# A change to a kernel

A Trainium2 kernel in raw Bass. Each change is traced through the code before it is run; then its result is given, and at the end why.

## The inputs

From the reference program:

~~~python
D_MODEL = 1024
BATCH = 1
SEQ = 256
DEPTH = 2
N_A = DEPTH // 2
N_B = DEPTH - N_A
CONV_W = 3
N_HEADS = 8
HEAD_DIM = D_MODEL // N_HEADS
BLOCK = 256
TOPK = 3
Q_CHUNK = 32
ROT_DIM = HEAD_DIM // 4
ROPE_THETA = 500000.0
MEM_LEN = 256
MEM_HEADS = 4
MEM_HEAD_DIM = D_MODEL // MEM_HEADS
D_FF = ((8 * D_MODEL + 3 * 256 - 1) // (3 * 256)) * 256
EPS = 1e-6
DEPTH_2 = 1
DN_HEADS = 8
DN_HEAD_DIM = 128
DN_WIDTH = DN_HEADS * DN_HEAD_DIM
CONV_K = 5
CHUNK = 64
MLA_HEADS = 8
Q_LORA = 512
KV_LORA = 256
NOPE_DIM = 128
ROPE_DIM = 64
V_DIM = 128
QK_DIM = NOPE_DIM + ROPE_DIM
MLA_WIDTH = MLA_HEADS * V_DIM
ROPE_THETA_2 = 10000.0
Q_BLOCK = 128
N_EXPERTS = 16
CAPACITY_FACTOR = 2
D_EXPERT = 1024
N_BRANCHES = 2
N_MOD = 6
IN_SPLITS = (3 * DN_WIDTH,
             DN_WIDTH,
             2 * DN_HEADS,
             2 * DN_HEADS,
             Q_LORA,
             KV_LORA,
             ROPE_DIM,
             N_BRANCHES * D_MODEL)
N_IN = sum(IN_SPLITS)
def setup_inputs(seed=0):
    out = dict(first_inputs(seed))
    for name, value in second_inputs(seed + 1).items():
        if name != "x":
            out[name + "_2"] = value
    return out
def setup_inputs(seed=0):
    import zlib
    import numpy as np
    out = dict(_drawn_inputs(seed))
    spreads = {}
    factors = {'norm_mem': 8.0,
     'norm_memkv': 8.0,
     'norm_ffn': 3.278,
     'norm_final': 2.714,
     'kv_norm': 8.0,
     'b_mod_2': 4.165,
     'g_mix_2': 5.612,
     'a_log_2': 2.745,
     'dn_o_gain_2': 8.0,
     'q_gain_2': 8.0,
     'w_uq_2': 3.131,
     'kv_gain_2': 8.0,
     'g_ffn_2': 5.005}
    for name, (base, spread) in spreads.items():
        noise = np.random.default_rng([zlib.crc32(name.encode()), seed]).standard_normal(out[name].shape)
        drawn = base * np.exp(spread * noise) if base else spread * noise
        out[name] = __import__('jax').numpy.asarray(drawn.astype(out[name].dtype))
    for name, factor in factors.items():
        out[name] = (out[name] * factor).astype(out[name].dtype)
    return out
~~~

## The kernel

This version passes the check below. Parts that the changes do not touch are left out, as marked.

~~~python
import math
import concourse.bass as bass
import numpy as np
from concourse import mybir
ALU = mybir.AluOpType
ACT = mybir.ActivationFunctionType
F32 = mybir.dt.float32
F32R = mybir.dt.float32r
I32 = mybir.dt.int32
AX_X = mybir.AxisListType.X
P = 128
EPS = 1e-6
# ... lines 13 to 17 left out
SEQ = 256
D = 1024
KT = D // P
# ... lines 21 to 23 left out
ROT = 32
# ... lines 25 to 28 left out
CH = 64
# ... lines 30 to 38 left out
class Queue:
# ... lines 40 to 42 left out
    def do(self, fn, *after):
        self.n += 1
        def run(e):
            for sem, value in after:
                e.wait_ge(sem, value)
            fn(e).then_inc(self.sem, 1)
        self.ops.append(run)
        return (self.sem, self.n)
    def raw(self, fn):
        self.ops.append(fn)
class Chain:
    def __init__(self, e, sem, base):
        self.e, self.sem, self.base, self.k = e, sem, base, 0
# ... lines 56 to 64 left out
def build(nc, A, out):
    sbuf_at = {}
    top = [0]
    def place(name, shape, dt, offset=None):
        size = 4 * int(np.prod(shape[1:]))
        if offset is None:
            offset = top[0]
            top[0] += (size + 31) // 32 * 32
        sbuf_at[name] = offset
        return nc.alloc_sbuf_tensor_at(name, list(shape), dt, offset=BASE + offset)
    BASE = (nc.sbuf_base + 63) // 64 * 64
    S = {n: nc.alloc_semaphore(n) for n in (
        "pe_done", "act_done", "dve_done", "pool_done", "sp_done",
        "pe_chain", "act_chain", "dve_chain", "pool_chain",
        "hi_ready", "lo_ready", "chunk_used", "act_evac", "dve_evac")}
    raw_in = [nc.alloc_semaphore(f"raw_in{s}") for s in range(RING)]
# ... lines 81 to 88 left out
    raw = [place(f"w_raw{s}", [P, CHUNK_W], F32) for s in range(RING)]
    whi = [place(f"w_hi{s}", [P, CHUNK_W], F32R) for s in range(RING)]
    wlo = [place(f"w_lo{s}", [P, CHUNK_W], F32R, offset=sbuf_at[f"w_raw{s}"]) for s in range(RING)]
    side = [place(f"w_mod{s}", [P, 2, D], F32) for s in range(RING)]
    ident = place("ident", [P, P], F32)
    ones = place("ones", [P, P], F32)
    vcol = place("vcol", [P, 256], F32)
# ... lines 96 to 102 stand in the diff
    h_hi = place("h_hi", [P, KT, SEQ], F32R)
    h_lo = place("h_lo", [P, KT, SEQ], F32R)
    xn = place("xn", [P, TT, D], F32)
    a_hi = place("a_hi", [P, FT, SEQ], F32R)
    a_lo = place("a_lo", [P, FT, SEQ], F32R)
    invf = place("invf", [P, 2], F32)
    F0 = top[0]
    class Stream:
        n = 0
        evac_a = 4
# ... lines 113 to 115 left out
    st = Stream()
    def all_used():
        return (S["chunk_used"], RING + st.n)
    def act_evacs():
        return (S["act_evac"], st.evac_a)
# ... lines 121 to 123 left out
    def finish(rows_done, rows):
        stored = nc.alloc_semaphore("stored")
        waits = [all_used(), dve_evacs(), act_evacs(), (S["pool_done"], pool.n)]
# ... lines 127 to 135 left out
        with nc.Block() as block:
            for engine, queue in ((block.tensor, pe), (block.scalar, act), (block.vector, dve),
                                  (block.gpsimd, pool), (block.sync, sp)):
                def run(e, queue=queue):
                    for op in queue.ops:
                        op(e)
                engine(run)
# ... lines 143 to 161 left out
    def load_chunks(n, source, base, beside=None):
        def run(e):
            def one(c, u):
                slot = (base + u) % RING
                m = base + c
                e.wait_ge(S["chunk_used"], m + 1)
                for dst, src in halves(source(c, raw[slot])):
                    e.dma_start(dst, src).then_inc(raw_in[slot], 16)
                if beside and c in beside:
                    beside[c](e)
            if beside:
                for c in range(n):
                    one(c, c % RING)
            else:
                loop(e, n, one)
# ... lines 177 to 195 left out
    def gemm(n, source, pe_chunk, act_chunk=None, dve_chunk=None, ready=(), act_ready=(),
             dve_ready=(), follow=AHEAD, act_links=0, dve_links=0, banks_of=None, width=CHUNK_W,
             bank0=None, beside=None):
        base = st.n
# ... lines 200 to 204 left out
        st.bank = (b0 + n) % RING
# ... lines 206 to 210 left out
        def run_pe(e):
            for sem, value in ready:
# ... lines 213 to 235 left out
        def runner(split, chunk, waits, sem, evbase, links, chain):
            def run(e):
                def one(c, u):
                    splits(e, c, u, split)
                    if chunk is not None:
                        if isinstance(c, int) and c == 0:
                            for s_, v_ in waits:
                                e.wait_ge(s_, v_)
                        e.wait_ge(S["chunk_used"], RING + base + c + 1)
                        ch = Chain(e, chain[0], chain[1] + c * links)
                        chunk(e, c, (u + b0) % RING, ch).then_inc(sem, 1)
                        assert ch.k == links, (ch.k, links)
                if chunk is not None and n >= 2 * RING:
                    for s_, v_ in waits:
                        e.wait_ge(s_, v_)
                loop(e, n, one)
# ... lines 252 to 263 left out
    def chunk_in_parts(source, parts, bk=None, act_chunk=None, dve_chunk=None, act_ready=(), dve_ready=(), dve_links=0, by_dve=False, split_at=0, beside=None, apart=False):
        base, ea, ev, slot = st.n, st.evac_a, st.evac_v, st.n % RING
# ... lines 266 to 270 left out
        st.bank = (bk + 1) % RING
# ... lines 272 to 286 left out
        def run_act(e):
# ... lines 288 to 291 left out
            if ins is not None:
                ins.then_inc(S["act_evac"], 1)
# ... lines 294 to 319 left out
    def cols(W, width=256, first=0):
        K = W.shape[0]
        v = W.rearrange("(k p) n -> p k n", p=P)
        k = K // P
        def source(c, slot):
            return [(slot[:, 0:k * width].rearrange("p (k n) -> p k n", k=k),
                     v[:, :, bass.ds(c * width + first, width)])]
        return source
    def fm_chunk(bh, bl, width=256, kts=KT):
        fs = width // P
        def chunk(e, c, u, slot):
            by_tile = st.tiles is not None
            for f, k in ([(f, k) for k in range(kts) for f in range(fs)] if by_tile else
                         [(f, k) for f in range(fs) for k in range(kts)]):
                dst = G[u][:, f * SEQ:(f + 1) * SEQ]
                if f == 0:
                    wait_tile(e, k)
                begin = k == 0 and (f == 0 or not by_tile)
                end = k == kts - 1 and (f == fs - 1 or not by_tile)
                lo, hi_ = k * width + f * P, k * width + (f + 1) * P
                e.matmul(dst, whi[slot][:, lo:hi_], bh[:, k, :], start=begin, stop=False)
                e.matmul(dst, whi[slot][:, lo:hi_], bl[:, k, :], start=False, stop=False)
                ins = e.matmul(dst, wlo[slot][:, lo:hi_], bh[:, k, :], start=False, stop=end)
            return ins
        return chunk
    def tm_chunk(bh, bl, width=256, kts=KT):
        def chunk(e, c, u, slot):
            for t in range(TT):
                dst = G[u][:, t * width:(t + 1) * width]
                for k in range(kts):
                    if t == 0:
                        wait_tile(e, k)
                    xs = slice(t * P, (t + 1) * P)
                    w0, w1 = whi[slot][:, k * width:(k + 1) * width], wlo[slot][:, k * width:(k + 1) * width]
                    e.matmul(dst, bh[:, k, xs], w0, start=(k == 0), stop=False)
                    e.matmul(dst, bh[:, k, xs], w1, start=False, stop=False)
                    ins = e.matmul(dst, bl[:, k, xs], w0, start=False, stop=(k == kts - 1))
            return ins
        return chunk
    def fm_part(bh, bl, f, ks=range(KT), width=256):
# ... lines 360 to 368 left out
    def tm_part(bh, bl, t, ks=range(KT), width=256):
# ... lines 370 to 390 left out
    def copy_fm(dst):
        flat = dst.rearrange("p k t -> p (k t)")
        return lambda e, c, u, ch: e.activation(flat[:, bass.ds(c * BANK, BANK)], G[u][:, :], ACT.Copy)
    def copy_tm(dst, width=256, first=0):
        return lambda e, c, u, ch: e.activation(
            dst[:, :, bass.ds(first + c * width, width)],
            G[u][:, 0:TT * width].rearrange("p (t n) -> p t n", t=TT), ACT.Copy)
    def add_tm(dst, width=256):
        def chunk(e, c, u, ch):
            d = dst[:, :, bass.ds(c * width, width)]
            return e.tensor_tensor(d, d, G[u][:, :].rearrange("p (t n) -> p t n", t=TT), ALU.add)
        return chunk
# ... lines 403 to 406 left out
    for n_, k_ in VROWS:
# ... lines 408 to 413 left out
    misc = nc.alloc_semaphore("vectors_in")
    mix_in = nc.alloc_semaphore("first_gain_in")
    x_in = nc.alloc_semaphore("x_in")
    pos_in = nc.alloc_semaphore("positions_in")
    ang = place("ang", [P, 4, SEQ], F32, offset=sbuf_at["a_hi"] + 16384)
    pos_f = place("pos_f", [P, 2, SEQ], F32, offset=sbuf_at["a_hi"] + 20480)
    angles = place("angles", [P, 4, SEQ], F32, offset=sbuf_at["a_lo"] + 16384)
# ... lines 421 to 425 left out
    def load_vectors(e):
        for n_, k_ in VROWS[1:]:
# ... lines 428 to 432 left out
        e.dma_start(vrow[0:48, 2, :], A["b_mod_2"].rearrange("a (k p) -> (a k) p", p=P)).then_inc(misc, 16)
        e.dma_start(invf[:, :], A["inv_freq"]).then_inc(pos_in, 16)
        for j, nm in enumerate(("positions", "positions_2")):
            e.dma_start(pos_i[:, j, :], A[nm].broadcast_to((P, SEQ))).then_inc(pos_in, 16)
    MISC = (misc, 16 * (len(VROWS) + 1))
    t_ones = pool.do(lambda e: e.memset(ones[:, :], 1.0))
    t_nh = pool.do(lambda e: e.memset(neg_half[:, :], -0.5))
# ... lines 440 to 446 stand in the diff
        for fill, base in ((-1.0, -(n_ // 2)), (1.0, n_ // 2)):
            t = pool.do(lambda e, fill=fill, base=base: e.affine_select(
# ... lines 449 to 456 stand in the diff
    for n_ in range(4):
        dve.raw(lambda e, n_=n_: e.memset(small[:, 179 + n_:180 + n_], 0.0).then_inc(S["act_evac"], 1))
        dve.raw(lambda e, n_=n_: e.memset(small[:, 168 + n_:169 + n_], 0.0).then_inc(S["dve_evac"], 1))
        dve.raw(lambda e, n_=n_: e.memset(small[:, 172 + n_:173 + n_], 0.0).then_inc(S["lo_ready"], 1))
    xfree = {0: None, 1: None, 2: None, 3: None}
    def w5col(w, k):
        return vcol[:, 128 + w * 24 + k:129 + w * 24 + k]
    slot_of = {"n": 0}
    def rstd_rows(src, ready, width, half=None, by_act=False):
# ... lines 466 to 468 left out
        a_ = dve.do(lambda e: e.tensor_tensor_reduce(
            out=xn[:, 0, 0:width], in0=src[:, 0, :], in1=src[:, 0, :], scale=1.0, scalar=0.0,
            op0=ALU.mult, op1=ALU.add, accum_out=ss[:, 0:1]), *ready)
        b_ = act.do(lambda e: e.activation(xn[:, 1, 0:width], src[:, 1, :], ACT.Square,
                                           accum_out=ss[:, 1:2]), *(half or ready))
# ... lines 474 to 484 left out
    def norm_rows(src, ready, half=None, by_act=False):
        rs, t = rstd_rows(src, ready, D, half, by_act)
        t0 = dve.do(lambda e: e.tensor_scalar(xn[:, 0, :], src[:, 0, :], rs[:, 0:1], None, ALU.mult), t)
        t1 = act.do(lambda e: e.activation(xn[:, 1, :], src[:, 1, :], ACT.Copy, scale=rs[:, 1:2]), t)
        return [t0, t1]
    def turn_rows(src, ready, by_pair=None):
        toks = []
        for j in range(KT // 2):
            w = list(ready) + (by_pair[j] if by_pair else []) + [t_id] + ([xfree[j]] if xfree[j] else [])
# ... lines 494 to 502 left out
    def split_features(toks, gain, free, into=None, behind=None):
        tls = []
        to_hi, to_lo = into or (h_hi, h_lo)
        for j in range(KT // 2):
            tp = toks[j]
            pair = [(2 * j + kk, X[j][:, kk * SEQ:(kk + 1) * SEQ]) for kk in range(2)]
            for k, xj in pair:
                th = act.do(lambda e, k=k, xj=xj: e.activation(to_hi[:, k, :], xj, ACT.Copy, scale=gain(k)),
# ... lines 511 to 545 left out
    def norm_to_features(src, ready, gain, free, vector=None):
# ... lines 547 to 551 left out
    def attention(heads, kts, scale, score, v, pbuf, ptbuf, ready, causal=None, free=(), vector=None, beside=None, behind=None, ahead=None):
# ... lines 553 to 613 left out
        def values(h, tc):
# ... lines 615 to 624 left out
            th = act.do(lambda e: e.activation(a_hi[:, h * kts:(h + 1) * kts, :], o3, ACT.Copy), tok, *free)
# ... lines 626 to 631 left out
        ts = scores(0)
        tp = softmax(0, ts)
        for h in range(heads):
            if h + 1 < heads:
                ts = scores(h + 1)
# ... lines 637 to 656 left out
    xn_rope = place("xn_rope", [P, KT, SEQ], F32, offset=sbuf_at["xn"])
    qT = place("qT", [P, KT, SEQ], F32, offset=F0)
    kT = place("kT", [P, KT, SEQ], F32, offset=F0 + 8192)
# ... lines 660 to 673 left out
    MW = D // 4
# ... lines 675 to 680 left out
    mod_used = nc.alloc_semaphore("mod_used")
    side_in = [nc.alloc_semaphore(f"mod_in{s}") for s in range(RING)]
# ... lines 683 to 685 left out
    def mod_load(v_, j):
        n_ = MOD_ORDER.index(v_)
        def load(e):
            if n_:
                e.wait_ge(mod_used, 4 * (n_ - 1) + j + 1)
            e.dma_start(side[j][:, :, :], A["w_mod_2"][0].rearrange("(k p) n -> p k n", p=P)
                        [:, 2 * j:2 * j + 2, v_ * D:(v_ + 1) * D]).then_inc(side_in[j], 16)
        return load
    def modulate(v_, j):
        n_ = MOD_ORDER.index(v_)
# ... lines 696 to 715 left out
    mem_in = nc.alloc_semaphore("mem_in")
# ... lines 717 to 724 left out
    def unread_identity(n):
        def run(e):
            e.wait_ge(*t_id)
            for _ in range(n):
                e.matmul(G[2][:, 0:P], ident[:, :], ident[:, :], start=True, stop=True)
# ... lines 730 to 738 left out
    th = split_features(turned, lambda k: col("norm_mix", k), [t_gain])
# ... lines 740 to 753 left out
    t_ang = t
    W = A["conv_w_in"][0]
    def copy_bc(first):
        return lambda e, c, u, ch: e.activation(bc_flat[:, (first + c) * BANK:(first + c + 1) * BANK], G[u][:, :], ACT.Copy)
    gemm(4, cols(W), fm_chunk(h_hi, h_lo), act_chunk=copy_bc(0), ready=[th])
# ... lines 759 to 761 left out
    pe.do(lambda e: e.transpose(V0[:, 0:V1], vrow[0:V1, 0, :], ident[0:V1, 0:V1]), MISC, (mix_in, 16), t_id, xfree[0])
# ... lines 763 to 769 left out
    mem_rows = norm_rows(mem, [(mem_in, 16), th], by_act=True)
    gemm(4, cols(W, first=D), fm_chunk(h_hi, h_lo), act_chunk=copy_bc(4))
    t_bc = act_evacs()
    def conv_chunk(e, c, u, ch):
        k0 = 2 * c
        z2 = zT[:, k0:k0 + 2, CONV1 - 1:PADZ]
        ch.link(e.tensor_tensor(z2, G[u][:, :].rearrange("p (k t) -> p k t", k=2), cT[:, k0:k0 + 2, :], ALU.mult))
        for w in range(CONV1):
            for k in (k0, k0 + 1):
# ... lines 779 to 785 left out
                ch.link_but_one(ins, last=(w, k) == (CONV1 - 1, k0 + 1))
        y2 = cT[:, k0:k0 + 2, :]
        ch.link(e.tensor_tensor(y2, y2, bT[:, k0:k0 + 2, :], ALU.mult))
        ch.link(e.tensor_copy(a_hi[:, k0:k0 + 2, :], y2))
        return e.tensor_tensor(a_lo[:, k0:k0 + 2, :], y2, a_hi[:, k0:k0 + 2, :].bitcast(F32), ALU.subtract)
    h2 = (a_hi[:, 8:16, :], a_lo[:, 8:16, :])
    keys2 = [place("keys2a", [P, 6, SEQ], F32, offset=sbuf_at["a_lo"] + 16 * SEQ * 4),
             place("keys2b", [P, 2, SEQ], F32, offset=sbuf_at["a_hi"] + 16 * SEQ * 4)]
    t_memkv = split_features(turn_rows(xn, mem_rows), lambda k: col("norm_memkv", k), [t_vcol], into=h2)
    ev0 = st.evac_v
    gemm(4, cols(W, first=2 * D), fm_chunk(h_hi, h_lo), dve_chunk=conv_chunk, dve_links=9,
         dve_ready=[t_bc, t_z0, t_vcol])
    t_conv_out = dve_evacs()
    tiles_of[t_conv_out] = [(S["dve_evac"], ev0 + k // 2 + 1) for k in range(KT)]
    gemm(4, cols(A["mem_w_kv"][0]), fm_chunk(*h2), act_chunk=copy_fm(kT), ready=[t_memkv], act_ready=[t_conv_out],
# ... lines 801 to 807 stand in the diff
        x_ready = dve_evacs()
        rows = norm_rows(x, [x_ready])
        if l == 0:
            gemm(2, cols(W, first=D), tm_chunk(*features), act_chunk=copy_tm(vv), act_ready=[x_ready])
        else:
            gemm(1, cols(W, first=D + 512), tm_chunk(*features), act_chunk=copy_tm(vv, first=512), act_ready=[x_ready],
                 beside={0: mod_load(4, 0)})
        tx = split_features(turn_rows(xn, rows), lambda k: col("norm_mem", 8 * l + k), [all_used()], into=into)
        if l == 0:
            gemm(2, cols(W, first=D + 512), tm_chunk(*features), act_chunk=copy_tm(vv, first=512))
        else:
            gemm(1, cols(W, first=D + 768), tm_chunk(*features), act_chunk=copy_tm(vv, first=768), beside={0: mod_load(4, 1)})
        gemm(4, cols(A["mem_w_q"][l]), fm_chunk(*into), act_chunk=copy_fm(qT), ready=[tx], act_ready=[tx],
             beside={j: mod_load(4, 2 + j) for j in range(2)} if l else None)
        def score(e, h, t_, dst):
            for k in (2 * h, 2 * h + 1):
                ins = e.matmul(dst, qT[:, k, t_ * P:(t_ + 1) * P], key(k), start=(k == 2 * h), stop=(k == 2 * h + 1))
            return ins
        to = attention(4, 2, 256 ** -0.5, score, vv, (pb0, pb1), ptb, [act_evacs(), dve_evacs()], free=[all_used()],
                       vector=vector)
        gemm(4, cols(A["mem_w_o"][l]), tm_chunk(a_hi, a_lo), dve_chunk=add_tm(x), ready=[to])
        for j in range(4):
            sp.raw(mod_load((2, 5)[l], j))
    def ffn(l, prepare=None, between=None, after_bank=None):
        tx = norm_to_features(x, [dve_evacs()], lambda k: col("norm_ffn", 8 * l + k), [all_used()], vector=(2, 5)[l])
        prepared = prepare() if prepare else None
        W = A["ffn_w_gu"][l].rearrange("(k p) (h n) -> p k h n", p=P, h=2)
# ... lines 835 to 838 left out
        def act_silu(e, c, u, ch):
            e.wait_ge(S["dve_evac"], ev0 + c - 1)
            return e.activation(silu_g[:, u % 2, :], G[u][:, 0:SEQ], ACT.Silu)
        ea0, ev0 = st.evac_a, st.evac_v
        def dve_gate(e, c, u, ch):
            e.wait_ge(S["act_evac"], ea0 + c + 1)
            pr = prod_g[:, u % 2, :]
            ch.link(e.tensor_tensor(pr, silu_g[:, u % 2, :], G[u][:, SEQ:2 * SEQ], ALU.mult))
            ch.link(e.tensor_copy(a_hi[:, bass.ds(c, 1), :], pr.rearrange("p (a t) -> p a t", a=1)))
            return e.tensor_tensor(a_lo[:, bass.ds(c, 1), :], pr.rearrange("p (a t) -> p a t", a=1),
                                   a_hi[:, bass.ds(c, 1), :].bitcast(F32), ALU.subtract)
        gemm(FT, source, fm_chunk(h_hi, h_lo), act_chunk=act_silu, dve_chunk=dve_gate, dve_links=2,
             ready=[tx], act_ready=[tx], dve_ready=[tx], beside={5: load_late} if l else None)
# ... lines 852 to 857 left out
        for b in DOWN_BANKS:
            t_, hf = b // 2, b % 2
            xs = x[:, t_, hf * BANK:(hf + 1) * BANK]
            tok = dve.do(lambda e, b=b, xs=xs: e.tensor_tensor(xs, xs, G[b][:, :], ALU.add), done[b])
# ... lines 862 to 868 left out
    down_bank = nc.alloc_semaphore("down_bank")
    down_n = {"n": 0}
    def down(n, source, beside, held):
# ... lines 872 to 875 left out
        def chunk(e, c, u, slot):
            if c == 1:
                e.wait_ge(*all_gated)
            last = c == n - 1
            for kb in ([(kk, b) for b in DOWN_BANKS for kk in range(2)] if last else
                       [(kk, b) for kk in range(2) for b in DOWN_BANKS]):
                kk, b = kb
                if c == 0 and kk == 0:
                    for w in free[b]:
                        e.wait_ge(*w)
                k = 2 * c + kk
                for t_ in (b // 2,):
                    for hf in (b % 2,):
                        dst = G[2 * t_ + hf][:, :]
                        w0 = whi[slot][:, kk * D + hf * BANK:kk * D + (hf + 1) * BANK]
                        w1 = wlo[slot][:, kk * D + hf * BANK:kk * D + (hf + 1) * BANK]
                        xh, xl = a_hi[:, k, t_ * P:(t_ + 1) * P], a_lo[:, k, t_ * P:(t_ + 1) * P]
                        e.matmul(dst, xh, w0, start=(k == 0), stop=False)
                        e.matmul(dst, xh, w1, start=False, stop=False)
                        ins = e.matmul(dst, xl, w0, start=False, stop=(k == 2 * n - 1))
                if last and kk == 1 and b != DOWN_BANKS[-1]:
                    ins.then_inc(down_bank, 1)
            return ins
        gemm_straight(n, source, chunk, beside, held)
# ... lines 900 to 902 left out
    def gemm_straight(n, source, chunk, beside, held=0):
        base = st.n
        load_chunks(n, source, base, beside)
        def run_pe(e):
            for c in range(n):
                e.wait_ge(S["hi_ready"], base + c + 1)
                e.wait_ge(S["lo_ready"], RING + base + c + 1)
                chunk(e, c, c % RING, (base + c) % RING).then_inc(S["chunk_used"], 1)
        pe.raw(run_pe)
        def ahead(split, n):
            def run(e):
                loop(e, n, lambda c, u: split(e, base + c + AHEAD, (base + u + AHEAD) % RING))
            return run
# ... lines 916 to 918 left out
    def rope_fm(buf, tiles, tab, swap, rows, ready, tmp, first=0, between=None):
        n = (tiles + 1) // 2
        f = buf[0:rows, :, :].rearrange("p k t -> p (k t)")
        tf = tmp[0:rows, :, :].rearrange("p k t -> p (k t)")
        for j in range(n):
            kk = min(2, tiles - 2 * j)
            b = (first + j) % 4
            w = list(ready) + ([xfree[b]] if xfree[b] else [])
            cs = slice(j * BANK, j * BANK + kk * SEQ)
            tp = pe.do(lambda e, b=b, cs=cs, kk=kk: e.matmul(X[b][0:rows, 0:kk * SEQ], swap[:, :], f[:, cs],
                                                             start=True, stop=True), *w, t_swap)
            td = dve.do(lambda e, b=b, cs=cs, kk=kk: e.tensor_tensor(
                tf[:, cs].rearrange("p (k t) -> p k t", k=kk),
                X[b][0:rows, 0:kk * SEQ].rearrange("p (k t) -> p k t", k=kk),
                tab[:, 1:2, :].broadcast_to((rows, kk, SEQ)), ALU.mult), tp, t_rope, *ready)
            xfree[b] = td
            if between and j in between:
                between[j]()
# ... lines 937 to 942 stand in the diff
    for j in range(4):
        modulate(3, j)
    turned = turn_rows(xn, rows)
# ... lines 946 to 963 stand in the diff
        return chunk_in_parts(cols(A["mem_w_kv"][1], first=c * 256), [fm_part(h_hi, h_lo, f) for f in range(2)], bk=bk,
                              act_chunk=lambda e, c_, u, ch: e.activation(
                                  keys2[c // 3][:, 2 * c % 6:2 * c % 6 + 2, :], G[u][:, :].rearrange("p (k t) -> p k t", k=2), ACT.Copy))
    def values2_part(c, bk=None):
        return chunk_in_parts(cols(A["mem_w_kv"][1], first=D + c * 256), [tm_part(h_hi, h_lo, t_) for t_ in range(TT)], bk=bk,
# ... lines 969 to 975 stand in the diff
        pass
    def memory_parts():
        yield from keys2_part(2, bk=1)
        yield from keys2_part(3, bk=2)
        yield from values2_part(0, bk=0)
        yield from values2_part(1, bk=1)
    memory_side = memory_parts()
    def score1(e, h, t_, dst):
        return e.matmul(dst, qT[:, h, t_ * P:(t_ + 1) * P], kT[:, h, 0:(t_ + 1) * P], start=True, stop=True)
    to = attention(8, 1, 128 ** -0.5, score1, vv, (pb0, pb1), ptb, [t_q, t1, t_causal],
                   causal=causal, free=[all_used()], vector=0, beside={h: lambda: next(memory_side) for h in range(8)})
    gemm(4, cols(A["moba_w_o"][0]), tm_chunk(a_hi, a_lo), dve_chunk=add_tm(x), ready=[to])
    mem_attention(1, (h_hi, h_lo), h2, lambda k: keys2[k // 6][:, k % 6, :], 4)
# ... lines 989 to 999 left out
    gt_in, gfin_in = nc.alloc_semaphore("gt_in"), nc.alloc_semaphore("gfin_in")
    columns_in = nc.alloc_semaphore("feature_columns_in")
    def load_late(e):
        for w in mem_done:
            e.wait_ge(*w)
        for j, v_ in enumerate((2, 5)):
            e.dma_start(gtb[:, j, :], A["b_mod_2"][:, v_ * D:(v_ + 1) * D].broadcast_to((P, D))).then_inc(gt_in, 16)
        for dst, v_ in ((bpair[:, 0:8], A["b_mod_2"][:, 3 * D:4 * D]), (bpair[:, 8:16], A["b_mod_2"][:, 4 * D:5 * D]), (xgain, A["g_ffn_2"])):
            e.dma_start(dst, v_.rearrange("a (p k) -> (a p) k", k=KT)).then_inc(columns_in, 16)
        e.dma_start(gfin[:, :], A["norm_final"].rearrange("(a d) -> a d", a=1).broadcast_to((P, D))).then_inc(gfin_in, 16)
        for j, nm in enumerate(("a_log_2", "dt_bias_2")):
            e.dma_start(dtb[:, j, :], A[nm].rearrange("a b c -> a (b c)").broadcast_to((P, 16))).then_inc(gfin_in, 16)
    def modulation_prepare():
        after = [all_used(), dve_evacs()]
        row = t_mod["row"]
        t0 = dve.do(lambda e: e.memset(mexp[:, :], 0.0), *after)
        for c in range(4):
            cs = slice(32 * c, 32 * c + 32)
            t1 = dve.do(lambda e, c=c, cs=cs: e.tensor_copy(mexp[cs, c * MW:(c + 1) * MW], mrow[cs, :]), t0, row)
        t = dve.do(lambda e: e.tensor_reduce(srow[:, :], ident[:, :].rearrange("p (c v) -> p v c", c=4), AX_X, ALU.add), t_id, *after)
        for j, v_ in enumerate((2, 5)):
            t2 = dve.do(lambda e, j=j, v_=v_: e.tensor_scalar(sel[:, j, :], ones[:, :], srow[:, v_:v_ + 1], None, ALU.mult), t)
        return row, t1, t2
    def modulation_rows(prepared):
        row, t1, t2 = prepared
# ... lines 1025 to 1028 left out
        for j, (v_, gain) in enumerate(((0, None), (1, "g_mix_2"), (3, None), (4, "g_ffn_2"))):
# ... lines 1030 to 1056 left out
    def gained(t_, hf, xs, tok):
# ... lines 1058 to 1064 left out
        else:
            early = dve.do(lambda e: e.scalar_tensor_tensor(
# ... lines 1067 to 1074 left out
    def unread_at_seam(n):
        w = xfree[3]
        def run(e):
            e.wait_ge(*w)
            for _ in range(n):
                e.matmul(X[3][:, 0:SEQ], a_hi[:, 0, 0:P], a_hi[:, 1, :], start=True, stop=True)
# ... lines 1081 to 1084 left out
    t_roots = pool.do(lambda e: e.tensor_tensor(roots[:, 2:4], vq[:, 2:4], neg_half[:, 0:2], ALU.pow), t, t_nh)
# ... lines 1086 to 1089 left out
    for hf in range(2):
        hs = slice(hf * BANK, (hf + 1) * BANK)
        t0 = dve.do(lambda e, hs=hs: e.tensor_scalar(nrow[:, 0, hs], xn[:, 0, hs], roots[:, 2:3], None, ALU.mult), t_roots)
        t1 = act.do(lambda e, hs=hs: e.activation(nrow[:, 1, hs], xn[:, 1, hs], ACT.Copy, scale=roots[:, 3:4]), t_roots)
# ... lines 1094 to 1096 left out
    th = split_biased(turned, lambda k: mcol[:, 1, k:k + 1], lambda k: mcol[:, 0, k:k + 1], [tcol, all_used()], ht4)
    dve.raw(lambda e, m=st.n + AHEAD - 1: lo_split(e, m, m % RING))
# ... lines 1099 to 1120 left out
    NS = 8
# ... lines 1122 to 1144 left out
    ks = place("ks", [P, TT, NS, P], F32, offset=A0 + 22528)
# ... lines 1146 to 1156 left out
    conv_silu = nc.alloc_semaphore("conv_silu")
    class Conv:
# ... lines 1159 to 1175 left out
        def chunk(self, c, in_parts=False):
            if c == 0 and self.tz is None:
                self.clear()
            self.padded[c] = (S["act_evac"], st.evac_a + 1)
            self.turned[c] = (S["dve_evac"], st.evac_v + 1)
            if c:
                Conv.silus += 1
                self.silu[c - 1] = (conv_silu, Conv.silus)
            def act_pad(e, c_, u, ch):
                if c >= 2:
                    e.wait_ge(*self.turned[c - 2])
                ins = e.activation(pad[:, c % 2, :, 2:2 + SEQ], G[u][:, :].rearrange("p (k t) -> p k t", k=2), ACT.Copy)
                if c and in_parts == "apart":
                    ins.then_inc(S["act_evac"], 1)
                    return self.silu_of(e, c - 1)
                if c:
                    self.silu_of(e, c - 1)
                return ins
            def dve_conv(e, c_, u, ch):
                e.wait_ge(*self.padded[c])
                if c >= 2:
                    e.wait_ge(*self.silu[c - 2])
                for w in range(CONV2):
                    for f in range(2):
                        k = (c // 2) * 8 + self.h0 + (c % 2) * 2 + f
                        y = cy[:, c % 2, f, :]
                        src = pad[:, c % 2, f, w:w + SEQ]
                        ins = (e.tensor_scalar(y, src, w5col(w, k), None, ALU.mult) if w == 0 else
                               e.scalar_tensor_tensor(out=y, in0=src, scalar=w5col(w, k), in1=y, op0=ALU.mult, op1=ALU.add))
                        if (w, f) != (CONV2 - 1, 1):
                            ch.link_but_one(ins, last=(w == CONV2 - 1))
                return ins
            if in_parts:
                parts = [fm_part(h_hi, h_lo, f) for f in range(2)]
                if in_parts == "apart" and c < 5:
                    parts[1:] = [fm_part(h_hi, h_lo, 1, ks) for ks in (range(0, 4), range(4, 8))]
                return chunk_in_parts(self.source(c), parts, act_chunk=act_pad,
                                      dve_chunk=dve_conv, dve_links=9, dve_ready=[self.tz], apart=in_parts == "apart")
            gemm(1, self.source(c), fm_chunk(h_hi, h_lo), act_chunk=act_pad, dve_chunk=dve_conv, dve_links=9, banks_of="act",
                 act_ready=[self.tz, *self.free] if c == 0 else [], dve_ready=[self.tz])
# ... lines 1216 to 1220 left out
    def z_part(c, bk=None, pieces=2):
        return chunk_in_parts(cols(Win, first=C_Z + c * 256), [tm_part(h_hi, h_lo, t_, ks_) for t_ in range(TT) for ks_ in np.array_split(range(KT), pieces // 2)],
                              act_chunk=lambda e, c_, u, ch: e.activation(
                                  zs[:, :, c * 256:(c + 1) * 256], G[u][:, :].rearrange("p (t n) -> p t n", t=TT),
                                  ACT.Copy if c < 2 else ACT.Silu),
                              act_ready=[mod_done], bk=bk)
# ... lines 1227 to 1236 left out
    gemm(3, cols(Win, first=C_CQ), fm_chunk(h_hi, h_lo), act_chunk=lat_evac, ready=[th], act_ready=[th, t_x0])
# ... lines 1238 to 1251 left out
    gemm(1, kr_source, kr_chunk, act_chunk=kr_evac, width=KT * 96)
# ... lines 1253 to 1302 left out
    def uq_chunk(e, c, u, slot):
        e.wait_ge(*(xfree_at[c] if c < 3 else (S["act_evac"], ea_uq + c - 2)))
# ... lines 1305 to 1318 left out
    rotated_in = [nc.alloc_semaphore(f"rotated_in{c}") for c in range(4)]
# ... lines 1320 to 1332 left out
    gemm(4, uq_source, uq_chunk, act_chunk=uq_evac, ready=[t_lq], act_ready=[t_l], width=4 * 384,
         beside={c: uq_rotated(c) for c in range(4)})
# ... lines 1335 to 1337 left out
    def ukv(c, b):
        def chunk(e, c_, u, slot):
            e.wait_ge(*free_of_b)
            for hh in range(2):
                dst = G[u][:, hh * SEQ:(hh + 1) * SEQ]
                for k in range(2):
                    a_ = k * BANK + hh * 256
                    w0, w1 = whi[slot][:, a_:a_ + P], wlo[slot][:, a_:a_ + P]
                    e.matmul(dst, w0, a_hi[:, 12 + k, :], start=(k == 0), stop=False)
                    e.matmul(dst, w0, a_lo[:, 12 + k, :], start=False, stop=False)
                    e.matmul(dst, w1, a_hi[:, 12 + k, :], start=False, stop=(k == 1))
            for t_ in range(TT):
                dst = X[b][:, t_ * 256:(t_ + 1) * 256]
                xs = slice(t_ * P, (t_ + 1) * P)
                for k in range(2):
                    w0, w1 = (w[slot][:, k * BANK:(k + 1) * BANK].rearrange("p (h n) -> p h n", h=2)[:, :, P:2 * P] for w in (whi, wlo))
                    e.matmul(dst, a_hi[:, 12 + k, xs], w0, start=(k == 0), stop=False)
                    e.matmul(dst, a_hi[:, 12 + k, xs], w1, start=False, stop=False)
                    ins = e.matmul(dst, a_lo[:, 12 + k, xs], w0, start=False, stop=(k == 1))
            return ins
# ... lines 1358 to 1371 left out
        dve.do(lambda e, b=b, cs=cs: e.tensor_tensor(krz[b][cs, :], krr[cs, :], krt[cs, :], ALU.add), t, t_l)
    t_q = rope_fm(qr, 4, rope2, swap2, P, [t_uq, t_swap2], xn_rope)
# ... lines 1374 to 1391 left out
    for b in range(2):
        cs = slice(64 * b, 64 * b + 64)
        pool.do(lambda e, b=b, cs=cs: e.memset(blk[cs, cs], 1.0), t)
        pool.do(lambda e, b=b, cs=cs: e.memset(hal[cs, b, :], 1.0), t)
        t2 = pool.do(lambda e, b=b, cs=cs: e.memset(tri[cs, :, cs], 1.0), t)
        pool.do(lambda e, cs=cs: e.affine_select(out=id64[cs, :], in_=id64[cs, :], compare_op=ALU.not_equal,
                                                 fill=1.0, base=0, pattern=[[-1, CH]], channel_multiplier=1), t2)
        pool.do(lambda e, cs=cs: e.affine_select(out=tri[cs, 0, cs], in_=tri[cs, 0, cs], compare_op=ALU.is_ge,
                                                 fill=0.0, base=0, pattern=[[1, CH]], channel_multiplier=-1), t2)
        pool.do(lambda e, cs=cs: e.affine_select(out=tri[cs, 1, cs], in_=tri[cs, 1, cs], compare_op=ALU.is_ge,
                                                 fill=0.0, base=0, pattern=[[-1, CH]], channel_multiplier=1), t2)
        for m_, d_, sgn, op in ((0, 0, -1, ALU.is_gt), (0, 1, 1, ALU.is_gt), (1, 0, 1, ALU.is_ge),
                                (1, 1, -1, ALU.is_ge), (2, 0, 1, ALU.is_gt), (2, 1, -1, ALU.is_gt)):
            pool.do(lambda e, cs=cs, m_=m_, d_=d_, sgn=sgn, op=op: e.affine_select(
                out=msk[cs, m_, d_, :], in_=msk[cs, m_, d_, :], compare_op=op, fill=(OUT, -OUT, 0.0)[m_], base=0,
                pattern=[[sgn, CH]], channel_multiplier=-sgn), t2)
        for d_ in range(2):
            v_ = msk[cs, 0, d_, :].rearrange("p (n s) -> p n s", s=2)
            for base, sgn in ((0, 1), (1, -1)):
                t3 = pool.do(lambda e, v_=v_, base=base, sgn=sgn: e.affine_select(
                    out=v_, in_=v_, compare_op=ALU.is_ge, fill=OUT, base=base,
                    pattern=[[-2 * sgn, CH // 2], [0, 2]], channel_multiplier=sgn), pool_last())
        for l in range(6):
            sz = 2 ** (l + 1)
            v_ = lev[cs, l, :].rearrange("p (n s) -> p n s", s=sz)
            t3 = pool.do(lambda e, v_=v_, sz=sz: e.affine_select(
                out=v_, in_=v_, compare_op=ALU.is_ge, fill=0.0, base=0,
                pattern=[[-sz, CH // sz], [0, sz]], channel_multiplier=1), t2)
# ... lines 1420 to 1424 left out
        t3 = pool.do(lambda e, l=l, lower=lower: e.tensor_tensor(lev[:, l, :], lev[:, l, :], lower, ALU.subtract), t3)
# ... lines 1426 to 1430 left out
    beta, gg, gc, eg, be, ek, s1, s2 = (gb[:, j, :, :] for j in range(8))
    gate_t = {}
    def gates():
        t0 = act.do(lambda e: e.activation(beta, ab[:, :, 0:16], ACT.Exp, scale=-1.0), t_ab, t_rope2)
        t = dve.do(lambda e: e.tensor_tensor(s1, ab[:, :, 16:32], dtb[:, 1:2, :].broadcast_to((P, TT, 16)), ALU.add), t_ab, t_rope2, (gfin_in, 48))
        t1 = dve.do(lambda e: e.tensor_scalar(s2, s1, -1.0, None, ALU.mult), t)
        t1 = dve.do(lambda e: e.tensor_tensor(s2, s2, s1, ALU.min), t1)
        yield
        t1 = act.do(lambda e: e.activation(s2, s2, ACT.Exp), t1)
# ... lines 1440 to 1443 left out
        t1 = act.do(lambda e: e.activation(s2, s2, ACT.Ln, bias=1.0), t1)
        yield
        t1 = dve.do(lambda e: e.scalar_tensor_tensor(out=s1, in0=s1, scalar=0.0, in1=s2, op0=ALU.max, op1=ALU.add), t1, t)
        t1 = dve.do(lambda e: e.scalar_tensor_tensor(out=gg, in0=s1, scalar=-1.0, in1=dtb[:, 0:1, :].broadcast_to((P, TT, 16)),
                                                     op0=ALU.mult, op1=ALU.mult), t1, t2)
# ... lines 1449 to 1461 left out
        t1 = dve.do(lambda e: e.tensor_copy(gc, v3(bk[:, 0:32])), tp)
        t2 = dve.do(lambda e: e.tensor_tensor(s1, v3(bk[:, 32:64]), gc, ALU.subtract), t1)
        t3 = act.do(lambda e: e.activation(glb[:, :, :], bk[:, 64:128].rearrange("p (b s) -> p b s", b=2), ACT.Exp), tp, t2)
        bank_free[st.bank] = [t2, t3]
        gate_t["gc"] = t1
        t1 = act.do(lambda e: e.activation(eg, gc, ACT.Exp), t1)
# ... lines 1468 to 1485 left out
    class Group:
# ... lines 1487 to 1567 left out
        def masks(self, bk, bfree, *free):
# ... lines 1569 to 1585 left out
            for t_ in range(TT):
                btv = streams(beta, h0)[:, t_, :, :]
                t = dve.do(lambda e, t_=t_: e.tensor_tensor(as4(f4(Tm, t_)), as4(f4(eT, t_)), g4(t_, 0), ALU.mult), tb[t_], tqk[0], *free)
                for d_ in range(2):
                    t2 = dve.do(lambda e, t_=t_, d_=d_, btv=btv: e.tensor_tensor(
                        Tm[:, t_, d_ * 4:d_ * 4 + 4, :], Tm[:, t_, d_ * 4:d_ * 4 + 4, :],
                        btv[:, d_, :].rearrange("p (h a) -> p h a", a=1).broadcast_to((P, 4, CH)), ALU.mult), t)
                t_T = dve.do(lambda e, t_=t_: e.tensor_tensor(f4(Tm, t_), idb, f4(Tm, t_), ALU.subtract), t2)
# ... lines 1594 to 1607 left out
        def inverse(self, bk, bfree, turn_bank, hooks, scaled_free, *free):
# ... lines 1609 to 1661 left out
            def scaled_keys_dve(turned, t_):
                from_, store, b, tp = turned[t_]
                for d_ in range(2):
                    gv = streams(ek, self.h0)[:, t_, d_, :].rearrange("p (h a) -> p h a", a=1).broadcast_to((P, 4, P))
                    tok = dve.do(lambda e, d_=d_, gv=gv: e.tensor_tensor(
# ... lines 1667 to 1670 left out
            def scaled_values(turned, t_):
                from_, store, b, tp = turned[t_]
                for c in (2 * t_, 2 * t_ + 1):
                    cs = slice(64 * (c % 2), 64 * (c % 2) + 64)
                    for d_ in range(2):
                        step = 3 - c if d_ else c
                        gv = streams(beta, self.h0)[cs, t_, d_, :].rearrange("p (h a) -> p h a", a=1).broadcast_to((64, 4, P))
                        tok = dve.do(lambda e, cs=cs, step=step, gv=gv: e.tensor_tensor(
# ... lines 1679 to 1708 left out
        def recur(self, bk, bfree, *free):
# ... lines 1710 to 1717 left out
            for step in range(4):
                way = [(d_, *place_of(d_, step)) for d_ in range(2)]
                dst = early[:, step, :, :] if step < 2 else o_late[step - 2][:, :, :]
                if step:
# ... lines 1722 to 1742 left out
                    t_o = dve.do(lambda e, dst=dst, step=step: e.tensor_tensor(dst, w3(1), bc4(steps[:, 1, step, h0:h0 + 4]), ALU.mult),
# ... lines 1744 to 1841 left out
    to = attention(8, 1, 192 ** -0.5, score2, vm, (pb0, pb1), ptb, [t_ukv, t_rope2, t_kz], free=[all_used()],
                   beside={"first": z_second, **{h: lambda h=h: beside_head(h) for h in range(1, 8)}},
                   behind={h: lambda h=h: behind_head(h) for h in (2, 4, 7)},
                   ahead={h: lambda h=h: ahead_of_head(h) for h in (2, 4)})
# ... lines 1846 to 1848 left out
        gemm(1, cols(Win, first=col0 + c * 256), tm_chunk(h_hi, h_lo), act_chunk=sig_tm(dst, func, c * 256), act_ready=list(free))
# ... lines 1850 to 1856 left out
        def chunk(e, c_, u, ch):
            cs = slice(c * 256, (c + 1) * 256)
            return e.tensor_tensor(merged[:, :, cs], G[u][:, :].rearrange("p (t n) -> p t n", t=TT), gat[:, :, cs], ALU.mult)
# ... lines 1860 to 1894 left out
        st.bank = (b + 1) % RING
# ... lines 1896 to 1921 left out
        for n_ in range(3):
# ... lines 1923 to 1943 left out
        return chunk_in_parts(cols(Win, first=C_G + c * 256), [tm_pairs(h_hi, h_lo, pairs[a_:b_]) for a_, b_ in ((0, 5), (5, 10), (10, 16))],
                              split_at=1 if c < 3 else None, act_chunk=lambda e, c_, u, ch: sig_tm(ga, ACT.Sigmoid, c * 256)(e, 0, u, ch), act_ready=group[0].done)
# ... lines 1946 to 2047 left out
    def dn_part(e, dst, slot, ks, ts=range(TT)):
# ... lines 2049 to 2071 left out
        b, waits = (dn_bank + 2) % RING, list(bank_free[(dn_bank + 2) % RING])
        def run(e):
            for w in waits:
                e.wait_ge(*w)
            for _ in range(n):
                e.matmul(G[b][:, 0:SEQ], f_hi(0)[:, 0:P], f_hi(1), start=True, stop=True)
# ... lines 2078 to 2081 left out
    def dn_chunk(c, ts=range(TT)):
        return lambda e, c_, u, slot: dn_part(e, G[u], slot, range(4, 8) if c < 2 else range(8), ts)
    def merge(c):
        def chunk(e, c_, u, ch):
            if c:
                e.wait_ge(S["dve_evac"], ev_m + c)
            cs = slice(c * 256, (c + 1) * 256)
            ch.link(e.tensor_tensor(mt[:, c % 2, :, :], G[u][:, :].rearrange("p (t n) -> p t n", t=TT), ga[:, :, cs], ALU.mult))
            return e.tensor_tensor(merged[:, :, cs], merged[:, :, cs], mt[:, c % 2, :, :], ALU.add)
# ... lines 2091 to 2104 left out
        th = act.do(lambda e: e.activation(h_hi[:, dsl, :], x3, ACT.Copy), tp)
# ... lines 2106 to 2111 left out
    rw_in = nc.alloc_semaphore("router_in")
# ... lines 2113 to 2145 left out
    E, C = N_EXP, CAP
# ... lines 2147 to 2156 left out
    four_in = [nc.alloc_semaphore(f"expert_four_in{m}") for m in range(4)]
    e_in = [nc.alloc_semaphore(f"expert_in{s_}") for s_ in range(NSLOT)]
# ... lines 2159 to 2197 left out
        for n_ in range(3):
# ... lines 2199 to 2201 left out
        def run(e):
            if c == 2:
                e.wait_ge(*t_gated)
            for n_ in ((3, 4), (5,), (6,))[c]:
                load_expert(e, n_)
# ... lines 2207 to 2213 left out
        def chunk(e, c_, u, ch):
            if c:
                e.wait_ge(S["dve_evac"], ev_r + c)
            cs = slice(c * 256, (c + 1) * 256)
            ch.link(e.tensor_tensor(mt[:, c % 2, :, :], G[u][:, :].rearrange("p (t n) -> p t n", t=TT),
                                    gt[:, 0:1, cs].broadcast_to((P, TT, 256)), ALU.mult))
            return e.tensor_tensor(x[:, :, cs], x[:, :, cs], mt[:, c % 2, :, :], ALU.add)
# ... lines 2221 to 2247 left out
        waits = [t_warm, xfree[3]]
        def run(e):
            for w in waits:
                e.wait_ge(*w)
            unread(e, X[3], n)
        pe.raw(run)
    def residual_in(t_):
        for hf in range(2):
# ... lines 2256 to 2367 left out
    for hf in range(2):
# ... lines 2369 to 2372 left out
    e_used, e_silu, e_hid, e_hT, e_yev, e_gates, e_out = (nc.alloc_semaphore(n_) for n_ in (
        "expert_chunk_used", "expert_silu", "expert_hidden", "expert_hidden_T",
        "expert_y_dve", "gates_turned", "expert_group_out"))
    XG, XD, XT = X[0:2], X[2], X[3]
    chunk_at = {key: n_ for n_, key in enumerate(order())}
    W4 = D // 4
    def expert_chunk(e, name, x_, j, dst, lhs):
        n_ = chunk_at[name, x_, j]
        e.wait_ge(*landed(n_))
# ... lines 2382 to 2389 left out
        def run(e):
            e.wait_ge(*gathered)
            expert_chunk(e, "w_gate_2", 0, j, XG[0][:, 0:W4], lambda k: xeT[:, k, 0:C])
        pe.raw(run)
    for n_, (hf, k) in enumerate((hf, k) for hf in range(2) for k in range(KT)):
# ... lines 2395 to 2403 left out
        if n_ in (2, 4, 6, 8):
# ... lines 2405 to 2427 left out
        for n_ in range(NSLOT, SINGLE):
# ... lines 2429 to 2433 left out
        for n_ in range(NCH - 4, NCH):
# ... lines 2435 to 2493 left out
    g2_in = nc.alloc_semaphore("g_final_in")
    def act_experts(e):
# ... lines 2496 to 2502 left out
        for x_ in range(E):
            silu(x_)
            if x_ == E - 1:
                e.dma_start(gf2[:, :], A["g_final_2"].rearrange("(a d) -> a d", a=1).broadcast_to((P, D))).then_inc(g2_in, 16)
# ... lines 2507 to 2543 left out
    for n_, (hf, t_) in enumerate((hf, t_) for hf in range(2) for t_ in range(TT)):
# ... lines 2545 to 2574 left out
    arrays, A = {}, {}
# ... lines 2576 to 2578 left out
        A[name] = nc.dram_tensor(f"in_{name}_dram", a.shape, mybir.dt.from_np(a.dtype), kind="ExternalInput").ap()
# ... lines 2580 to 2583 left out
~~~

## The check

Each version is built for the chip and then run in the instruction-level simulator with its race detector on. The run must end, and the outputs must be finite and agree with the reference within bounds. A version can fail by a data race, a semaphore race, a deadlock, NaN or inf, wrong values, a read of memory that it has not written, or a refusal by the build. The simulator fills memory that was never written with NaN and refuses most reads of bytes that still belong to an earlier tile.

## Change 1, to the kernel above

~~~diff
--- before.py
+++ after.py
@@ -96,7 +96,7 @@
     small = place("small", [P, 192], F32)
     neg_half = place("neg_half", [P, 4], F32)
     eps = place("eps", [P, 4], F32)
-    swap1 = place("swap1", [ROT, ROT], F32)
+    sign1 = place("sign1", [ROT, 2], F32)
     rope1 = place("rope1", [ROT, 2, SEQ], F32)
     rope2 = place("rope2", [P, 2, SEQ], F32)
     x = place("x", [P, TT, D], F32)
@@ -440,7 +440,9 @@
     t = pool.do(lambda e: e.memset(eps[:, :], EPS))
     t_eps = pool.do(lambda e: e.memset(eps[:, 0:1], 128 * EPS), t)
     pool.do(lambda e: e.memset(ident[:, :], 0.0))
-    t = pool.do(lambda e: e.memset(swap1[:, :], 0.0))
+    t = pool.do(lambda e: e.memset(sign1[:, :], -1.0))
+    t_sign = pool.do(lambda e: e.affine_select(out=sign1[:, :], in_=sign1[:, :], compare_op=ALU.is_ge, fill=1.0,
+                                               base=ROT // 2 - 1, pattern=[[0, 2]], channel_multiplier=-1), t)
     t_id = pool.do(lambda e: e.affine_select(out=ident[:, :], in_=ident[:, :], compare_op=ALU.not_equal,
                                              fill=1.0, base=0, pattern=[[-1, P]], channel_multiplier=1), t)
     def half_swap(sw, n_, t):
@@ -449,8 +451,7 @@
                 out=sw, in_=sw, compare_op=ALU.not_equal, fill=fill, base=base,
                 pattern=[[-1, n_]], channel_multiplier=1), t)
         return t
-    t = half_swap(swap1[:, :], ROT, t_id)
-    t_swap = t
+    t_swap = t_id
     for n_ in range(4):
         dve.raw(lambda e, n_=n_: e.memset(small[:, 164 + n_:165 + n_], 0.0).then_inc(S["chunk_used"], 1))
     act.do(lambda e: e.activation(small[:, 160:161], neg_half[:, 0:1], ACT.Square), t_nh)
@@ -801,7 +802,9 @@
          beside={j: mod_load(1, j) for j in range(4)})
     for j, (tab, n_) in enumerate(((rope1, ROT), (rope2, P))):
         for q in range(2):
-            t_rope = act.do(lambda e, j=j, q=q, tab=tab, n_=n_: e.activation(tab[:, q, :], angles[0:n_, 2 * j + q, :], ACT.Sin), t_ang)
+            signed = {"scale": sign1[:, 0:1]} if (j, q) == (0, 1) else {}
+            t_rope = act.do(lambda e, j=j, q=q, tab=tab, n_=n_, signed=signed: e.activation(
+                tab[:, q, :], angles[0:n_, 2 * j + q, :], ACT.Sin, **signed), t_ang, t_sign)
     gemm(4, cols(A["conv_w_out"][0]), tm_chunk(a_hi, a_lo), dve_chunk=add_tm(x), ready=[t_conv_out])
     def mem_attention(l, features, into, key, vector):
         W = A["mem_w_kv"][l]
@@ -937,6 +940,39 @@
         b3 = buf[0:rows, 0:tiles, :]
         t = dve.do(lambda e: e.tensor_tensor(b3, b3, tab[:, 0:1, :].broadcast_to((rows, tiles, SEQ)), ALU.mult), td, tp)
         return dve.do(lambda e: e.tensor_tensor(b3, b3, tmp[0:rows, 0:tiles, :], ALU.add), t)
+    rows_swapped = [nc.alloc_semaphore(f"rows_swapped{hf}") for hf in range(2)]
+    swaps = {"n": 0}
+    def swap_rows(buf, tmp, hf):
+        ks = slice(4 * hf, 4 * hf + 4)
+        def run(e):
+            for to, from_ in ((0, ROT // 2), (ROT // 2, 0)):
+                e.dma_start(tmp[to:to + ROT // 2, ks, :], buf[from_:from_ + ROT // 2, ks, :]).then_inc(rows_swapped[hf], 16)
+        return run
+    def copy_and_swap(buf, tmp, ready):
+        evacs = st.evac_a
+        swap = swap_rows(buf, tmp, 0)
+        def chunk(e, c, u, ch):
+            if c == 2:
+                e.wait_ge(S["act_evac"], evacs + 2)
+                e.wait_ge(*ready)
+                swap(e)
+            return copy_fm(buf)(e, c, u, ch)
+        return chunk
+    def rope_rows(buf, tmp, tab, evacs):
+        swaps["n"] += 1
+        swap = swap_rows(buf, tmp, 1)
+        def last_swap(e):
+            e.wait_ge(*evacs)
+            swap(e)
+        act.raw(last_swap)
+        for hf in range(2):
+            landed = (rows_swapped[hf], 32 * swaps["n"])
+            b3, t3 = (v_[0:ROT, 4 * hf:4 * hf + 4, :] for v_ in (buf, tmp))
+            times = lambda v_, q: dve.do(lambda e: e.tensor_tensor(v_, v_, tab[:, q:q + 1, :].broadcast_to((ROT, 4, SEQ)), ALU.mult),
+                                         landed, t_rope, evacs)
+            ts, tc = times(t3, 1), times(b3, 0)
+            t = dve.do(lambda e, b3=b3, t3=t3: e.tensor_tensor(b3, b3, t3, ALU.add), ts, tc)
+        return t
     mem_attention(0, h2, (h_hi, h_lo), lambda k: kT[:, k, :], 1)
     tx, tx1, _ = ffn(0)
     rows = norm_rows(x, [tx], tx1)
@@ -946,18 +982,18 @@
     th = split_features(turned, lambda k: col("kv_norm", k), [all_used()])
     th2 = split_features(turned, lambda k: col("norm_mix", 8 + k), [all_used()], into=h2,
                          behind=tiles_of[th])
-    gemm(4, cols(A["w_kv"]), fm_chunk(h_hi, h_lo), act_chunk=copy_fm(kT), ready=[th], act_ready=[th2])
+    gemm(4, cols(A["w_kv"]), fm_chunk(h_hi, h_lo), act_chunk=copy_and_swap(kT, xn_rope, th2), ready=[th], act_ready=[th2])
     t_k = act_evacs()
     v_first = chunk_in_parts(cols(A["w_kv"], first=D), [tm_part(h_hi, h_lo, t_) for t_ in range(TT)],
                              act_chunk=lambda e, c, u, ch: copy_tm(vv)(e, 0, u, ch))
     next(v_first)
-    t1 = rope_fm(kT, KT, rope1, swap1, ROT, [t_k, th2], xn_rope)
+    t1 = rope_rows(kT, xn_rope, rope1, t_k)
     for _ in v_first:
         pass
     rows = norm_rows(mem, [(mem_in, 16), t1])
     gemm(3, cols(A["w_kv"], first=D + 256), tm_chunk(h_hi, h_lo), act_chunk=copy_tm(vv, first=256))
     t_memkv = split_features(turn_rows(xn, rows), lambda k: col("norm_memkv", 8 + k), [all_used()])
-    gemm(4, cols(A["moba_w_q"][0]), fm_chunk(*h2), act_chunk=copy_fm(qT), ready=[th2], act_ready=[t_memkv],
+    gemm(4, cols(A["moba_w_q"][0]), fm_chunk(*h2), act_chunk=copy_and_swap(qT, xn_rope, t_memkv), ready=[th2], act_ready=[t_memkv],
          beside={j: mod_load(0, j) for j in range(4)})
     t_q = act_evacs()
     def keys2_part(c, bk=None):
@@ -969,7 +1005,7 @@
                               act_chunk=lambda e, c_, u, ch: copy_tm(vv, first=c * 256)(e, 0, u, ch))
     k_first = keys2_part(0)
     next(k_first)
-    t1 = rope_fm(qT, KT, rope1, swap1, ROT, [t_q, t_memkv], xn_rope)
+    t1 = rope_rows(qT, xn_rope, rope1, t_q)
     for _ in k_first:
         pass
     for _ in keys2_part(1):
~~~

### Trace

1. The hunks in order.
 - Hunk 1: `swap1` [32,32] becomes `sign1` [32,2]; a slot of 128 bytes becomes one of 32.
 - Hunk 2: Pool memsets `sign1` to -1 and applies an affine_select, giving token `t_sign`.
 - Hunk 3: the half swap of `swap1` goes; `t_swap = t_id`.
 - Hunk 4: the Sin for (j,q)=(0,1) takes `scale=sign1[:, 0:1]`; all four Sins wait for `t_sign`.
 - Hunk 5: new semaphores `rows_swapped0/1`, and new `swap_rows`, `copy_and_swap`, `rope_rows`.
 - Hunks 6 and 7: the kT and qT projections evacuate through `copy_and_swap`, and `rope_rows` replaces `rope_fm` (PE matmuls into X[0..3]). The scratch is `xn_rope`, the bytes of `xn`.

2. Sign values. The select keeps the input where `15 - p >= 0` and fills 1.0 elsewhere, so p=0..15 hold -1 and p=16..31 hold +1. In the old matrix, base -16 with fill -1 set rows p=m+16, so output m<16 was -f[m+16]. Base +16 with fill 1 gave output m≥16 as +f[m-16]. The new form places f[16..31] in rows 0..15 and f[0..15] in rows 16..31, times sign·sin. ACTIVATE computes `func(scale*in+bias)`, and sin(-a) = -sin(a). The signs agree.

3. Does negation leave the table's range? The lines that reduce `angles` are left out. A reduction to an interval around zero stays in it when negated; the printed lines show no other form. The operand is a [32,1] fp32 SBUF pointer beside `angles[0:32]`, and ScalarE takes scale pointers of that kind. Only rope1's sine is signed. The printed user of `rope2` still goes through `rope_fm` with `swap2`, so its sine has to stay unsigned, and it does.

4. Pool ordering. `memset(ident)` is increment N-1, `memset(sign1)` is N, the sign select is N+1 and the ident select is N+2. The sign select waits for N. The ident select also waits for N, which counts the ident memset. Could N+2's increment satisfy a wait for N+1 early? The Trainium skill's TensorE page describes GpSimd as strict FIFO per Q7 core, and its GPSIMD page has an instruction complete only when all eight cores are done. Each core therefore finishes its share of the sign select before its share of the ident select, so completions follow issue. The Sins wait for `t_sign`, and sign1's bytes are written by then.

5. Removed work. The half-swap ops on swap1 go, and with them a later `t`. `rope_fm` still waits for `t_swap`, now `t_id`, and its printed call with `swap2` passes `t_swap2` separately. Any left-out use of `swap1` cannot be judged; the printed uses were the two calls replaced. The X banks keep the `xfree` token of their previous reader. Since no new PE write or DVE read of X replaces the old ones, those older tokens still cover every access.

6. First projection, `copy_and_swap(kT, xn_rope, th2)`. `evacs = st.evac_a` is taken while the arguments are built, before gemm adds its four. With n=4 the indices are Python integers, as other four-chunk callbacks with plain slices such as `conv_chunk` need, so `c == 2` holds once.
 - c=0 writes kT flat 0..511 (k 0,1) and c=1 writes 512..1023 (k 2,3).
 - At c=2, ACT waits for `evacs + 2`, so both are complete, then for th2, and issues two DMAs reading k 0..3, the slice `4*hf:4*hf+4` for hf=0.
 - The c=2 and c=3 activations write k 4..7, disjoint from those reads.
 The callback returns the activation, so `.then_inc` lands on it. No chain link is made and `act_links` is 0.

7. Is `xn` free when the DMAs write it? Its last readers are the transposes of `turn_rows(xn, rows)`. Both splits read the X banks after their `tp` tokens, and th2 is the later split's end. Waiting for th2 therefore covers every transpose. The Sync engine and ScalarE are the HWDGE issuers, and a plain SBUF-to-SBUF copy without a cast is allowed there. Both sides take 16 partitions from dim 0, with later dims inside the row. Source and destination are different buffers.

8. Second half. `last_swap` waits for `t_k`, all four evacuations, then copies k 4..7. The wait is on completion increments of ACT's own earlier activations, so it does not lean on issue order. Could ACT be blocked behind something that needs the new DVE ops? `next(v_first)` may queue split work before `last_swap`; its exact lines are left out. The V chunk's remaining PE parts do not consume rope results, so the printed dependencies form no cycle.

9. Semaphore counts. Each half has two DMAs of 16, so round 1 reaches 32 and round 2 reaches 64. `swaps["n"]` is 1, then 2, and `landed` is computed at build time as 32, then 64. The Trainium skill's DMA page warns that a partial count with two DMAs on one semaphore does not identify which data landed. Here the wait is for the full sum of both. Can round 2 feed the round 1 wait? Round 2 starts after `t_memkv`, which comes through the transposes from `norm_rows(mem, [..., t1])`, and t1 is produced after both waits for 32. The increments are ordered after the waits.

10. DVE work in `rope_rows`. For hf=0, `times(t3, 1)` multiplies the swapped rows in place by signed sine, and `times(b3, 0)` multiplies kT rows by cosine. Both wait for `landed`, `t_rope` and `t_k`. `landed` proves that the DMAs finished reading kT rows 0..31, so the in-place write to b3 has no DMA read against it. The add waits for both products, covering same-engine read-after-write. `v_` and `q` are arguments of `times`, and b3, t3 are bound in the add's lambda, so the loop does not leak hf=1 into hf=0. The table broadcast is [32,1,256] to [32,4,256]. The hf=1 add has the larger `dve_done` value, so the returned token covers hf=0 too.

11. Reuse of `xn` after round 1. `norm_rows(mem, [(mem_in, 16), t1])` overwrites xn from DVE and ACT. Both squares get `ready`, which includes t1, after the last xn_rope read. That closes the write-after-read.

12. Round 2. `t_memkv` plays th2's part: it follows the transposes of the memory rows out of xn. Chunks 0 and 1 of qT are waited for as in step 6. `keys2_part(0)` writes `keys2`, outside xn. Attention receives both `t_q` and the new t1, so score1's reads of qT follow the adds, while kT's adds are ordered earlier through round 1.

13. Weighing. The riskiest new access is the early DMA write into `xn_rope` while the projection still runs. `e.wait_ge(*ready)` closes it, with `evacs + 2` closing its source read and the full 32 or 64 closing the DVE side. The remaining doubt is in omitted lines: other uses of `swap1`, the angle range, and the ACT work queued by `next(v_first)`. No printed line gives a failure, so the forecast is a pass.

Verdict before the run: it passes the check (chance of passing: 86 in 100).

### Result

The version passed the check. It also gave the right result on a Trainium2 chip.

## Why change 1 passed

A near version failed with a semaphore race:

~~~text
SemaphoreRace: DVE (I-15150) waits for semaphore $129 rows_swapped >= 32, which can be met by Activation (I-12878) (incremented it to 16), Activation (I-12879) (incremented it to 32) and also by Activation (I-12890) (incremented it to 48), Activation (I-12891) (incremented it to 64): on hardware the wait may pass after either.
~~~

From that version to this one:

~~~diff
--- before.py
+++ after.py
@@ -941,5 +941,5 @@
         t = dve.do(lambda e: e.tensor_tensor(b3, b3, tab[:, 0:1, :].broadcast_to((rows, tiles, SEQ)), ALU.mult), td, tp)
         return dve.do(lambda e: e.tensor_tensor(b3, b3, tmp[0:rows, 0:tiles, :], ALU.add), t)
-    rows_swapped = nc.alloc_semaphore("rows_swapped")
+    rows_swapped = [nc.alloc_semaphore(f"rows_swapped{hf}") for hf in range(2)]
     swaps = {"n": 0}
     def swap_rows(buf, tmp, hf):
@@ -947,6 +947,5 @@
         def run(e):
             for to, from_ in ((0, ROT // 2), (ROT // 2, 0)):
-                e.dma_start(tmp[to:to + ROT // 2, ks, :], buf[from_:from_ + ROT // 2, ks, :]).then_inc(rows_swapped, 16)
-        swaps["n"] += 2
+                e.dma_start(tmp[to:to + ROT // 2, ks, :], buf[from_:from_ + ROT // 2, ks, :]).then_inc(rows_swapped[hf], 16)
         return run
     def copy_and_swap(buf, tmp, ready):
@@ -961,5 +960,5 @@
         return chunk
     def rope_rows(buf, tmp, tab, evacs):
-        swapped = swaps["n"]
+        swaps["n"] += 1
         swap = swap_rows(buf, tmp, 1)
         def last_swap(e):
@@ -968,5 +967,5 @@
         act.raw(last_swap)
         for hf in range(2):
-            landed = (rows_swapped, 16 * (swapped + 2 * hf))
+            landed = (rows_swapped[hf], 32 * swaps["n"])
             b3, t3 = (v_[0:ROT, 4 * hf:4 * hf + 4, :] for v_ in (buf, tmp))
             times = lambda v_, q: dve.do(lambda e: e.tensor_tensor(v_, v_, tab[:, q:q + 1, :].broadcast_to((ROT, 4, SEQ)), ALU.mult),
~~~

The easiest place to break is the count of landed row swaps. In each round `copy_and_swap` issues two DMAs for half 0 at `c == 2`, and `last_swap` issues two for half 1. `last_swap` waits only for `evacs`, so all four can be in flight together.

The line that keeps this right is `rows_swapped = [nc.alloc_semaphore(f"rows_swapped{hf}") for hf in range(2)]`, with `landed = (rows_swapped[hf], 32 * swaps["n"])`. Each wait asks for everything issued so far on its half's semaphore: 32, then 64.

The near version had one semaphore, and its half 0 waited for 16 * 2 = 32. The message shows that wait (I-15150) being met by I-12878 and I-12879, or by I-12890 and I-12891, which are likely half 0's and half 1's DMAs. The message gives the rule. The Trainium skill's DMA page agrees: DMAs in flight on one semaphore can fill each other's count, so each in-flight slot needs its own.

Across rounds, half 0's next DMAs wait for `t_memkv`, which follows `norm_rows(mem, [(mem_in, 16), t1])`. That `t1` comes after both waits for 32. The simulator and the chip run both passed this version; no chip run of the near version is shown.

The trace in hindsight. Step 9 decided it: it counts two DMAs per half, requires the full sum, and orders round 2 behind `t1`. It did not mention that half 1's DMAs could fill half 0's count on a shared semaphore, though its count of 32 per half already excludes that here. Step 3 (the `angles` range), step 5 (other uses of `swap1`) and step 8 (queued `v_first` work) rested on left-out lines. Steps 6 and 7 also leaned on the unprinted `loop` and the unprinted end of `split_features`. The pass settles these doubts for this build and these inputs.

To carry over. When a change splits a transfer into DMA groups that can be in flight together, check that each separately awaited group has its own semaphore and waits for its full total. Then check that the next round's increments are ordered after the previous round's waits, or after the increments that those waits counted.
